# Timing of the deferred RoPE write-back for the second dilation group of head pair 1

A Trainium2 kernel in Tile, reviewed for correctness before it was run.

## The reference

~~~python
import jax
import jax.numpy as jnp
from jax import lax
import numpy as np
D_MODEL = 1024
BATCH = 1
SEQ = 512
DEPTH = 2
N_MIXERS = 2
N_ATTN_LAYERS = (DEPTH + 1) // 2
N_MLSTM_LAYERS = DEPTH // 2
DIL_CONFIGS = ((128, 1), (512, 4), (2048, 16))
N_GROUPS = len(DIL_CONFIGS)
ATTN_HEADS = 8
ATTN_HEAD_DIM = 128
ATTN_WIDTH = ATTN_HEADS * ATTN_HEAD_DIM
ATTN_IN_WIDTH = N_GROUPS * 3 * ATTN_WIDTH
ROT_DIM = ATTN_HEAD_DIM // 4
ROPE_THETA = 500000.0
BLOCK = 128
MLSTM_HEADS = 8
MLSTM_QK_DIM = D_MODEL // 2 // MLSTM_HEADS
MLSTM_V_DIM = D_MODEL // MLSTM_HEADS
QK_WIDTH = MLSTM_HEADS * MLSTM_QK_DIM
MLSTM_IN_WIDTH = 2 * QK_WIDTH + 2 * D_MODEL + 2 * MLSTM_HEADS
MLSTM_CHUNK = 64
CONV_WIDTH = 4
D_FF = -(-8 * D_MODEL // (3 * 256)) * 256
RMS_EPS = 1e-6
kernel_name = 'hybrid_dilated_attn_mlstm'
def rms_norm(x, g):
    xf = x.astype(jnp.float32)
    y = xf * lax.rsqrt(jnp.mean(xf * xf, axis=-1, keepdims=True) + RMS_EPS)
    return y.astype(x.dtype) * g.astype(x.dtype)
def apply_partial_rope(t, positions):
    half = ROT_DIM // 2
    inv_freq = ROPE_THETA ** (-jnp.arange(half, dtype=jnp.float32) * 2.0 / ROT_DIM)
    ang = positions.astype(jnp.float32)[..., None] * inv_freq
    cos = jnp.cos(ang)[:, :, None, :]
    sin = jnp.sin(ang)[:, :, None, :]
    tf = t.astype(jnp.float32)
    x1 = tf[..., :half]
    x2 = tf[..., half:ROT_DIM]
    out = jnp.concatenate([x1 * cos - x2 * sin, x2 * cos + x1 * sin, tf[..., ROT_DIM:]], axis=-1)
    return out.astype(t.dtype)
def banded_window_attention(q, k, v, window):
    *lead, L, hd = q.shape
    nb = -(-L // BLOCK)
    Lp = nb * BLOCK
    pad = [(0, 0)] * len(lead) + [(0, Lp - L), (0, 0)]
    def blocks(t):
        return jnp.pad(t, pad).reshape(*lead, nb, BLOCK, hd)
    def with_prev(t):
        prev = jnp.concatenate([jnp.zeros_like(t[..., :1, :, :]), t[..., :-1, :, :]], axis=-3)
        return jnp.concatenate([prev, t], axis=-2)
    qb = blocks(q)
    kk = with_prev(blocks(k))
    vv = with_prev(blocks(v))
    s = jnp.einsum('...iqd,...ikd->...iqk', qb, kk).astype(jnp.float32)
    blk = jnp.arange(nb)[:, None, None]
    a = jnp.arange(BLOCK)[None, :, None]
    c = jnp.arange(2 * BLOCK)[None, None, :]
    dist = a + BLOCK - c
    valid = (dist >= 0) & (dist <= window) & ((blk - 1) * BLOCK + c >= 0)
    s = jnp.where(valid, s, -jnp.inf)
    m = jnp.max(s, axis=-1, keepdims=True)
    p = jnp.exp(s - m)
    den = jnp.sum(p, axis=-1, keepdims=True)
    o = jnp.einsum('...iqk,...ikd->...iqd', (p / den).astype(v.dtype), vv)
    lse = (m + jnp.log(den))[..., 0]
    o = o.reshape(*lead, Lp, hd)[..., :L, :]
    lse = lse.reshape(*lead, Lp)[..., :L]
    return o, lse
def dilated_window_attention(q, k, v, window, dilation):
    B, S, H, hd = q.shape
    L = S // dilation
    def to_sub(t):
        return t.reshape(B, L, dilation, H, hd).transpose(0, 2, 3, 1, 4)
    o, lse = banded_window_attention(to_sub(q), to_sub(k), to_sub(v), window // dilation)
    o = o.transpose(0, 3, 1, 2, 4).reshape(B, S, H, hd)
    lse = lse.transpose(0, 3, 1, 2).reshape(B, S, H)
    return o, lse
def dilated_attention_mixer(xn, positions, w_in, w_out):
    B, S, _ = xn.shape
    proj = (xn @ w_in).reshape(B, S, N_GROUPS, 3, ATTN_HEADS, ATTN_HEAD_DIM)
    scale = ATTN_HEAD_DIM ** -0.5
    outs = []
    lses = []
    for g, (window, dilation) in enumerate(DIL_CONFIGS):
        q = apply_partial_rope(proj[:, :, g, 0], positions) * scale
        k = apply_partial_rope(proj[:, :, g, 1], positions)
        v = proj[:, :, g, 2]
        o, lse = dilated_window_attention(q, k, v, window, dilation)
        outs.append(o)
        lses.append(lse)
    wts = jax.nn.softmax(jnp.stack(lses), axis=0)
    o = jnp.einsum('gbsh,gbshd->bshd', wts.astype(xn.dtype), jnp.stack(outs))
    return o.reshape(B, S, ATTN_WIDTH) @ w_out
def causal_depthwise_conv(t, w, b):
    out = lax.conv_general_dilated(
        t, w[:, None, :].astype(t.dtype), window_strides=(1,),
        padding=[(CONV_WIDTH - 1, 0)], dimension_numbers=('NWC', 'WIO', 'NWC'),
        feature_group_count=t.shape[-1])
    return out + b.astype(t.dtype)
def mlstm_chunk_step(carry, xs):
    C, n, m = carry
    q, k, v, ig, lf = xs
    L = q.shape[2]
    b = jnp.cumsum(lf, axis=-1)
    causal = jnp.tril(jnp.ones((L, L), dtype=bool))
    dmat = jnp.where(causal, b[..., :, None] - b[..., None, :] + ig[..., None, :], -jnp.inf)
    inter = b + m[..., None]
    m_t = jnp.maximum(inter, jnp.max(dmat, axis=-1))
    w_intra = jnp.exp(dmat - m_t[..., None])
    w_inter = jnp.exp(inter - m_t)
    sm = w_intra * jnp.einsum('bhtd,bhsd->bhts', q, k)
    num = jnp.einsum('bhts,bhsv->bhtv', sm, v) + w_inter[..., None] * jnp.einsum('bhtd,bhdv->bhtv', q, C)
    den = jnp.sum(sm, axis=-1) + w_inter * jnp.einsum('bhtd,bhd->bht', q, n)
    h = num / jnp.maximum(jnp.abs(den), jnp.exp(-m_t))[..., None]
    b_last = b[..., -1]
    decay = b_last[..., None] - b + ig
    m_new = jnp.maximum(b_last + m, jnp.max(decay, axis=-1))
    ws = jnp.exp(decay - m_new[..., None])
    carry_scale = jnp.exp(b_last + m - m_new)
    C_new = carry_scale[..., None, None] * C + jnp.einsum('bhs,bhsd,bhsv->bhdv', ws, k, v)
    n_new = carry_scale[..., None] * n + jnp.einsum('bhs,bhsd->bhd', ws, k)
    return (C_new, n_new, m_new), h
def mlstm_chunkwise(q, k, v, ig, lf):
    B, H, S, dk = q.shape
    dv = v.shape[-1]
    nc = S // MLSTM_CHUNK
    def to_chunks(t):
        return jnp.moveaxis(t.reshape(B, H, nc, MLSTM_CHUNK, *t.shape[3:]), 2, 0)
    init = (jnp.zeros((B, H, dk, dv), jnp.float32), jnp.zeros((B, H, dk), jnp.float32),
            jnp.zeros((B, H), jnp.float32))
    _, h = lax.scan(mlstm_chunk_step, init,
                    (to_chunks(q), to_chunks(k), to_chunks(v), to_chunks(ig), to_chunks(lf)))
    return jnp.moveaxis(h, 0, 2).reshape(B, H, S, dv)
def mlstm_mixer(xn, w_in, conv_w, conv_b, ig_bias, fg_bias, head_gain, w_out):
    B, S, _ = xn.shape
    proj = xn @ w_in
    qk_pre = proj[..., :2 * QK_WIDTH]
    v = proj[..., 2 * QK_WIDTH:2 * QK_WIDTH + D_MODEL]
    o_pre = proj[..., 2 * QK_WIDTH + D_MODEL:2 * QK_WIDTH + 2 * D_MODEL]
    gates = proj[..., 2 * QK_WIDTH + 2 * D_MODEL:].astype(jnp.float32)
    qk = jax.nn.silu(causal_depthwise_conv(qk_pre, conv_w, conv_b))
    ig = gates[..., :MLSTM_HEADS] + ig_bias.astype(jnp.float32)
    lf = jax.nn.log_sigmoid(gates[..., MLSTM_HEADS:] + fg_bias.astype(jnp.float32))
    def heads(t, d):
        return t.reshape(B, S, MLSTM_HEADS, d).transpose(0, 2, 1, 3).astype(jnp.float32)
    q = heads(qk[..., :QK_WIDTH], MLSTM_QK_DIM)
    k = heads(qk[..., QK_WIDTH:], MLSTM_QK_DIM) * (MLSTM_QK_DIM ** -0.5)
    vh = heads(v, MLSTM_V_DIM)
    h = mlstm_chunkwise(q, k, vh, ig.transpose(0, 2, 1), lf.transpose(0, 2, 1))
    h = h.transpose(0, 2, 1, 3)
    h = h * lax.rsqrt(jnp.mean(h * h, axis=-1, keepdims=True) + RMS_EPS)
    h = h.reshape(B, S, D_MODEL).astype(xn.dtype) * head_gain.astype(xn.dtype)
    return (h * jax.nn.sigmoid(o_pre)) @ w_out
def swiglu(xn, w_in, w_out):
    gu = xn @ w_in
    return (jax.nn.silu(gu[..., :D_FF]) * gu[..., D_FF:]) @ w_out
def setup_inputs(seed: int = 0) -> dict:
    key = jax.random.key(seed)
    ks = jax.random.split(key, 20)
    def dense(k, shape, fan_in):
        return jax.random.normal(k, shape, jnp.float32) * (fan_in ** -0.5)
    def gain(k, shape):
        return 1.0 + 0.05 * jax.random.normal(k, shape, jnp.float32)
    x = jax.random.normal(ks[0], (BATCH, SEQ, D_MODEL), jnp.float32)
    offset = jax.random.randint(ks[1], (BATCH, 1), 0, 4096, dtype=jnp.int32)
    positions = offset + jnp.arange(SEQ, dtype=jnp.int32)[None, :]
    return {
        'x': x,
        'positions': positions,
        'attn_norm': gain(ks[2], (N_ATTN_LAYERS, D_MODEL)),
        'attn_w_in': dense(ks[3], (N_ATTN_LAYERS, D_MODEL, ATTN_IN_WIDTH), D_MODEL),
        'attn_w_out': dense(ks[4], (N_ATTN_LAYERS, ATTN_WIDTH, D_MODEL), ATTN_WIDTH),
        'mlstm_norm': gain(ks[5], (N_MLSTM_LAYERS, D_MODEL)),
        'mlstm_w_in': dense(ks[6], (N_MLSTM_LAYERS, D_MODEL, MLSTM_IN_WIDTH), D_MODEL),
        'mlstm_conv_w': dense(ks[7], (N_MLSTM_LAYERS, CONV_WIDTH, 2 * QK_WIDTH), CONV_WIDTH),
        'mlstm_conv_b': 0.02 * jax.random.normal(ks[8], (N_MLSTM_LAYERS, 2 * QK_WIDTH), jnp.float32),
        'mlstm_ig_bias': 0.1 * jax.random.normal(ks[9], (N_MLSTM_LAYERS, MLSTM_HEADS), jnp.float32),
        'mlstm_fg_bias': 3.0 + 0.1 * jax.random.normal(ks[10], (N_MLSTM_LAYERS, MLSTM_HEADS), jnp.float32),
        'mlstm_head_gain': gain(ks[11], (N_MLSTM_LAYERS, D_MODEL)),
        'mlstm_w_out': dense(ks[12], (N_MLSTM_LAYERS, D_MODEL, D_MODEL), D_MODEL),
        'ffn_norm': gain(ks[13], (DEPTH, D_MODEL)),
        'ffn_w_in': dense(ks[14], (DEPTH, D_MODEL, 2 * D_FF), D_MODEL),
        'ffn_w_out': dense(ks[15], (DEPTH, D_FF, D_MODEL), D_FF),
        'final_norm': gain(ks[16], (D_MODEL,)),
    }
def reference(x, positions, attn_norm, attn_w_in, attn_w_out, mlstm_norm, mlstm_w_in,
              mlstm_conv_w, mlstm_conv_b, mlstm_ig_bias, mlstm_fg_bias, mlstm_head_gain,
              mlstm_w_out, ffn_norm, ffn_w_in, ffn_w_out, final_norm):
    h = x
    for i in range(DEPTH):
        j = i // N_MIXERS
        if i % N_MIXERS == 0:
            h = h + dilated_attention_mixer(rms_norm(h, attn_norm[j]), positions,
                                            attn_w_in[j], attn_w_out[j])
        else:
            h = h + mlstm_mixer(rms_norm(h, mlstm_norm[j]), mlstm_w_in[j], mlstm_conv_w[j],
                                mlstm_conv_b[j], mlstm_ig_bias[j], mlstm_fg_bias[j],
                                mlstm_head_gain[j], mlstm_w_out[j])
        h = h + swiglu(rms_norm(h, ffn_norm[i]), ffn_w_in[i], ffn_w_out[i])
    return rms_norm(h, final_norm)
_drawn_inputs = setup_inputs
def setup_inputs(seed=0):
    import zlib
    import numpy as np
    out = dict(_drawn_inputs(seed))
    spreads = {}
    factors = {'attn_norm': 2.711,
     'mlstm_conv_b': 4.767,
     'mlstm_ig_bias': 200.0,
     'mlstm_fg_bias': 32.08,
     'mlstm_head_gain': 5.13}
    for name, (base, spread) in spreads.items():
        noise = np.random.default_rng([zlib.crc32(name.encode()), seed]).standard_normal(out[name].shape)
        drawn = base * np.exp(spread * noise) if base else spread * noise
        out[name] = jnp.asarray(drawn.astype(out[name].dtype))
    for name, factor in factors.items():
        out[name] = (out[name] * factor).astype(out[name].dtype)
    return out
~~~

## The kernel before

This version passed the check below.

Parts that the change does not touch are left out, as marked.

~~~python
import itertools
import math
from contextlib import ExitStack, nullcontext
import numpy as np
import concourse.bass as bass
import concourse.tile as tile
from concourse import mybir
from concourse._compat import with_exitstack
F32 = mybir.dt.float32
F32R = mybir.dt.float32r
I32 = mybir.dt.int32
AF = mybir.ActivationFunctionType
ALU = mybir.AluOpType
AX = mybir.AxisListType
P = 128
SEQ = 512
D = 1024
KC = D // P
TB = SEQ // P
HALF = SEQ // 2
HEADS = 8
D_FF = 2816
FC = D_FF // P
EPS = 1e-6
NEG = -1e30
QK_SCALE = 128.0 ** -0.5
TWO_PI = 2.0 * math.pi
ROUND = 1.5 * 2.0 ** 23
# ... lines 29 to 32 left out
RUN_AT = (1, (4, 4.5, 5, 7, 7, 8, 9), (14.4, 15.4), (4, 5, 4))
PRODUCTS_FROM = 1
FIRST_AT = (2, (4, 4.5, None, 7, 7, 8, 9)) + RUN_AT[2:]
LAST_AT = (2, (3,), (), (4, 4, 4))
STACK_AT = (9, 11, 15, 17)
HEAD_AT = ((9, 10, 12), (10, 11, 13), (12, 13, 15), (13, 14, 16), (15, 16, 18), (16, 17, 19), (18, 19, 21),
           (19, 20, 21))
LAST_OUTPUTS = {6: 22, 7: 23}
W_BUFS = 3
PAD, WIDE, NARROW, TOKENS = 64, (0, 0), (16, 48), (48, 48)
SPLITS = [(0, 0), (0, 1), (1, 0)]
K_ID, K_MB, K_INV, K_SGN, K_MT, K_MA, K_M1, K_M2, K_G, K_END = (
    0, 128, 132, 133, 134, 262, 518, 646, 774, 902)
def shape_constants():
# ... lines 47 to 59 left out
    c[:, K_INV] = np.tile(inv, 8)
# ... lines 61 to 67 left out
):
# ... lines 69 to 71 left out
    def pool(stack, name, **kw):
        return stack.enter_context(tc.tile_pool(name=name, bufs=1, **kw))
# ... lines 74 to 77 left out
    cst = cp.tile([P, K_MT], F32, name="cst")
    ident = cst[:, K_ID:K_ID + P]
    nc.sync.dma_start(cst, consts[:, :K_MT])
    ones = cp.tile([P, 1], F32, name="ones")
    nc.vector.memset(ones, 1.0)
    ones_r = cp.tile([P, P], F32R, name="ones_r")
    nc.vector.tensor_copy(ones_r, ones.to_broadcast([P, P]))
    idle_w = xp.tile([P, 2, SEQ], F32R, tag="x%d" % (KC - 1), name="idle_w")[:, 0]
    nc.vector.tensor_copy(idle_w, ones.to_broadcast([P, SEQ]))
    idle_ps = ps.tile([P, 512], F32, tag="t", name="idle", bufs=1)
# ... lines 88 to 91 left out
    cols = cp.tile([P, 80], F32, name="cols")
    rows = None
    row_of = {"attn": 0}
    def load_rows(pool_):
        nonlocal rows
        rows = pool_.tile([80 - KC, P], F32, name="rows")
# ... lines 98 to 107 left out
    def transpose_rows():
        tp = ps.tile([P, 512], F32, tag="t", name="rowsT", bufs=1)
# ... lines 110 to 115 left out
    order = itertools.count()
    def defer(n, fn):
        later.append((tick[0] + n, next(order), fn))
    def advance():
# ... lines 120 to 128 left out
    fence = [None]
    def last_on(engine):
        for ins in reversed(nc.cur_bb.bb.instructions):
            if ins.engine == engine:
                return ins
    def last_on_pe():
        return last_on(mybir.EngineType.PE)
    def run(*fns):
# ... lines 137 to 141 left out
        for ins in nc.cur_bb.bb.instructions[n0:]:
            if ins.engine == end.engine and ins is not end:
                tc.add_manual_dep(end, ins.name, mybir.DependencyInfo(
# ... lines 145 to 148 left out
    def acc_tile(name):
        return ps.tile([P, 512], F32, tag="acc", name=name, bufs=3)
    def rsqrt_newton(tp_pool, v, n, name, y=None):
        if y is None:
            y = tp_pool.tile([P, n], F32, tag="rs_y%d" % n, name=name + "_y", bufs=2)
        a = tp_pool.tile([P, n], F32, tag="rs_a%d" % n, name=name + "_a", bufs=2)
# ... lines 155 to 161 left out
    def load_chunk(src, shape, name):
        n = int(np.prod(shape[1:]))
        view = lambda t: t[:, :n].rearrange("p (a b) -> p a b", a=shape[1])
        raw = wp.tile([P, 1024], F32, tag="wraw", name=name + "_w", bufs=W_BUFS)
# ... lines 166 to 181 left out
    def weights_tiles(name, at=WIDE):
        return [wp.tile([P, 1024 + PAD], F32R, tag="w" + x, name=name + "_" + x[0], bufs=W_BUFS)[:, o:o + 1024]
                for x, o in zip(("hi", "lo"), at)]
    def split_chunk(chunk, at=WIDE):
        raw, n, view, name = chunk
        if spare and next(splits) % (W_BUFS + 1) == W_BUFS:
            hi, lo = [spare[0].tile([P, 1024], F32R, tag="w%s4" % x, name=name + "_" + x[0]) for x in ("hi", "lo")]
# ... lines 189 to 212 left out
    def x_tiles(name):
        parts = [xp.tile([P, 2, SEQ], F32R, tag="x%d" % i, name="%s_%s%d" % (name, "hl"[i % 2], i // 2))
# ... lines 215 to 277 left out
    def wide_chunk(parts, ch, name):
        w = 512 // len(parts)
        raw = wp.tile([P, 1024], F32, tag="wraw", name="%s_k%d_w" % (name, ch), bufs=W_BUFS)
# ... lines 281 to 303 left out
    def inverse_rms(v, name, box=None, then=None):
        r = npl.tile([P, TB], F32, tag="rtok", name=name + "r", bufs=2)
        rbc = npl.tile([P, SEQ], F32, tag="rbc", name=name + "rbc")
        parts = {}
        def finish():
            nc.vector.tensor_scalar(v, v, 1.0 / D, EPS, op0=ALU.mult, op1=ALU.add)
            rsqrt_newton(npl, v, TB, name + "r", r)
            rhl = npl.tile([P, 2, TB], F32R, tag="rhl", name=name + "rhl", bufs=2)
            nc.vector.tensor_copy(rhl[:, 0], r)
            nc.vector.tensor_tensor(rhl[:, 1], r, rhl[:, 0].bitcast(F32), op=ALU.subtract)
            for part in range(2):
                dg = parts[part] = npl.tile([P, SEQ], F32R, tag=("ssum", "sq")[part], name=name + "dg",
# ... lines 316 to 319 left out
        def hook():
            bp = ps.tile([P, 512], F32, tag="t", name=name + "bc", bufs=1)
# ... lines 322 to 334 left out
    h = [hp.tile([P, SEQ], F32, tag="h", name="h%d" % k, bufs=KC + 1) for k in range(KC)]
    def squares_of(name):
        ssum = npl.tile([P, SEQ], F32, tag="ssum", name=name + "ssum")
        def add(k):
            if k == 0:
                nc.scalar.activation(ssum, h[k], AF.Square)
            else:
                sq = npl.tile([P, SEQ], F32, tag="sq", name=name + "sq", bufs=2)
# ... lines 343 to 345 left out
    with ExitStack() as actx:
# ... lines 347 to 350 left out
        R = 32
        mask_part = cst[:, K_MB:K_MB + 4]
        acst = ap.tile([P, K_END - K_MA], F32, name="acst")
# ... lines 354 to 356 left out
        cosn = ap.tile([P, SEQ], F32, name="cosn")
        sinn = ap.tile([P, SEQ], F32, name="sinn")
        def place(tag, name, shape=(P, 2, SEQ), dtype=F32):
            return vp.tile(list(shape), dtype, tag=tag, name=name)
        posi = ap.tile([P, SEQ], I32, tag="rot", name="posi")
        nc.scalar.dma_start(posi.rearrange("(c r) s -> c r s", c=4)[:, 0], positions[0:1].to_broadcast([4, SEQ]))
        warm = cp.tile([P, 1], F32, name="warm")
# ... lines 364 to 391 left out
        def tok_tile(name):
            return ap.tile([P, 2, SEQ], F32, tag="qk", name=name, bufs=6)
        attn_rows = vp.tile([KC, P], F32, name="attn_rows")
        nc.gpsimd.dma_start(attn_rows, attn_norm.rearrange("a (r p) -> (a r) p", p=P))
        xtok = ap.tile([P, TB, D], F32, tag="heads", name="x_tok")
        raws = [wp.tile([P, 1024], F32, tag="wraw", name="first%d_w" % i, bufs=W_BUFS) for i in range(2)]
# ... lines 398 to 407 left out
        xps = {}
        def behind(fn, *args, engine=mybir.EngineType.PE):
            with tc.issue_after(last_on(engine)):
                fn(*args)
        def x_in(k):
            tag, bufs = banks[k]
            tp = xps[k] = ps.tile([P, 512], F32, tag=tag, name="xT%d" % k, bufs=bufs)
# ... lines 415 to 417 left out
        def gains():
            tp = ps.tile([P, 512], F32, tag="acc", name="arT", bufs=3)
# ... lines 420 to 427 left out
        facc = [ps.tile([P, 512], F32, tag="o", name="a0g0q_%d" % m, bufs=2) for m in range(2)]
# ... lines 429 to 445 left out
        ss2 = ap.tile([P, 2, TB], F32, name="x_ss")
# ... lines 447 to 451 left out
        ACT, DVE = mybir.EngineType.Activation, mybir.EngineType.DVE
        def both(fn, *args):
            with tc.issue_after(last_on(ACT)):
                behind(fn, *args, engine=DVE)
        def x_quarter(q):
            for k in (2 * q, 2 * q + 1):
                behind(x_in, k)
        rope_turns()
        with tc.issue_after(last_on(DVE)):
            behind(gains)
        behind(rope_angles, engine=DVE)
        both(x_quarter, 0)
        both(first_split, 0)
        behind(idle, 4)
        behind(first_mm, 0)
        both(x_keep, 0)
        both(x_keep, 1)
# ... lines 469 to 472 left out
        both(first_split, 2)
        behind(first_mm, 1)
        both(x_keep, 2)
        both(x_keep, 3)
        behind(squares, 0, engine=ACT)
        x_quarter(3)
        both(first_split, 3)
        behind(first_mm, 2)
        for ch in range(2):
            both(lambda: ready.append(split_chunk(weight_chunk(w_in, ch, D, 4, "a0g0k_k%d" % ch))))
        behind(squares, 1, engine=ACT)
        v = npl.tile([P, TB], F32, tag="rs_v4", name="xv", bufs=2)
        nc.vector.tensor_tensor(v, ss2[:, 0], ss2[:, 1], op=ALU.add)
        behind(first_mm, 3)
        box = {}
        rbc, rtok, bc_hook = inverse_rms(v, "x", box)
        behind(box["finish"], engine=DVE)
        both(lambda: ready.append(wide_chunk(v12_parts(0), 0, "a0g12v")))
        for k in range(4, 8):
            behind(x_keep, k, engine=ACT)
        defer(5, transpose_rows)
        def by_block(t):
            return t.rearrange("p (c b j) -> p b c j", c=4, b=TB)
# ... lines 496 to 509 left out
        def rope(qk, rot, blocks, first=0, end=4, direct=False):
# ... lines 511 to 521 left out
            nc.vector.tensor_tensor(a, a, sh, op=ALU.add)
            def back(by_pool=False):
                for q in range(first, end):
                    if by_pool and not blocks and q > 1:
# ... lines 526 to 533 left out
                    else:
                        nc.scalar.activation(halves(qk[q // 2][:R], q % 2), two_m(rot[0][quarter(q)]), AF.Copy)
            return back
        oD = dp.tile([HEADS - 2, P, SEQ], F32, name="oD")
        hD = dp.tile([KC, P, SEQ], F32, name="hD")
# ... lines 539 to 541 left out
        def keep_head(k, op):
            t = npl.tile([P, SEQ], F32, tag="sq", name="o_keep", bufs=2)
            nc.scalar.activation(t, op, AF.Copy)
            nc.gpsimd.dma_start(oD[k], t)
        def bring_heads():
            t = ap.tile([P, HEADS - 2, SEQ], F32, tag="heads", name="oT")
# ... lines 548 to 550 left out
            bring_some(slice(0, 4))
            defer(4, lambda: bring_some(slice(4, 6)))
        def keep_tokens():
            for k in range(KC):
                nc.gpsimd.dma_start(hD[k], h[k])
        def bring_tokens():
            for k in range(KC):
                h[k] = hp.tile([P, SEQ], F32, tag="h", name="h%d" % k, bufs=KC + 1)
                nc.sync.dma_start(h[k], hD[k])
        def attention_pair(pr, qks):
            nm = "a%d" % pr
            mx = ap2.tile([P, 2, 2, 4], F32, tag="mx", name=nm + "mx", bufs=2)
            nb = ap2.tile([P, 2, 2, 4], F32, tag="nb", name=nm + "nb", bufs=2)
            own = ap2.tile([P, 2, 2, 2, 4], F32, tag="own", name=nm + "own", bufs=2)
            oth = ap2.tile([P, 2, 2, 2, 4], F32, tag="oth", name=nm + "oth", bufs=2)
            p, p0, p12 = [], [], []
            pts, vt, weight = {}, [], []
            def places():
                p.extend(ap2.tile([P, 15, P], F32, tag="p", name="%sp%d" % (nm, i), bufs=4) for i in range(2))
                p0.extend(t[:, :7] for t in p)
                p12.extend(t[:, 7:] for t in p)
            def value_tiles():
                v0 = ap2.tile([P, TB, 256], F32, tag="v0", name=nm + "v0")
                v12 = ap2.tile([P, 2, TB, 256], F32, tag="v12", name=nm + "v12")
# ... lines 575 to 588 left out
            def score_bank(i, name):
                return ps.tile([P, 512], F32, tag="so"[i], name=name, bufs=2)
            def scores0(q, k):
                inner = True
                for i in range(2):
# ... lines 594 to 617 left out
                    elif inner:
                        behind(negate, 0, i, engine=DVE)
                        if i and pr:
                            held_exps.append(lambda i=i: exponentials(0, i, False))
# ... lines 622 to 633 left out
                else:
                    defer(1, lambda: behind(exps, engine=ACT))
            banks_ = {}
            def scores12(gs=(1, 2)):
# ... lines 638 to 691 left out
            def exchange():
                ex = ap2.tile([P, 2, 2, 2, 4, 4], F32, tag="ex", name=nm + "ex")
# ... lines 694 to 698 left out
                xps = ps.tile([P, 512], F32, tag="o", name=nm + "xps", bufs=2)
                nc.tensor.matmul(xps[:, :P], perm, ex.rearrange("p s o i b c -> p (s o i b c)"), start=True, stop=True)
                ex2 = ap2.tile([P, 8, 4, 4], F32, tag="ex2", name=nm + "ex2")
# ... lines 702 to 707 left out
            def joint():
                exchange()
                cf = ap2.tile([P, 16], F32, tag="cf", name=nm + "cf", bufs=2)
                ee = ap2.tile([P, 2, 16], F32, tag="ee", name=nm + "ee", bufs=2)
# ... lines 712 to 737 left out
            def transposes(i):
                t = ap2.tile([P, 4, 15, R], F32, tag="p", name=nm + "pB", bufs=4)
                nc.vector.transpose(t.rearrange("p b n i -> p n b i"), p[i])
                d = pts[i] = dp.tile([4, R, 4, 15 * R], F32, tag="d", name=nm + "pD", bufs=2)
# ... lines 742 to 744 left out
            def bring(i, queue=nc.gpsimd):
                pt = ap2.tile([P, 4, 15, R], F32, tag="p", name=nm + "pT", bufs=4)
                queue.dma_start(pt.rearrange("p a n i -> p (a n i)"), pts[i].rearrange("b j a x -> (b j) (a x)"))
                pts[i] = pt
            def values(i, out=None):
                pt = pts[i]
                hs = slice(i * P, (i + 1) * P)
                op = ps.tile([P, 512], F32, tag="o", name=nm + "o", bufs=2)
# ... lines 753 to 767 left out
            def weigh_second():
                with tc.issue_after(copied[0]) if copied[0] is not None else nullcontext():
                    weigh(1)
            rest = (joint, lambda: behind(weigh, 0, engine=DVE), lambda: transposes(0), lambda: bring(0), weigh_second, lambda: transposes(1),
                    lambda: bring(1))
            if pr == HEADS // 2 - 1:
# ... lines 774 to 786 left out
        QK_ORDER = ("P1", "P5", "P6", "P2", "P7", "P3", "P4")
# ... lines 788 to 791 left out
        def load_part(pr, g, key):
# ... lines 793 to 796 left out
            if (pr, g, key) == (1, 0, "W11"):
                t = ap.tile([P, 1024], F32, tag="rot", name="a1g0W11")
            elif pr == 0 and key == "W11":
                t = place(("w1", "s1")[g - 1], "a0g%dW11" % g, (P, 1024))
            else:
                pool_, tag, bufs = (ap2, "wa", 1) if key == "W11" else (wp, "wraw", W_BUFS)
                t = pool_.tile([P, 1024], F32, tag=tag, name="a%dg%d%s" % (pr, g, key), bufs=bufs)
# ... lines 804 to 843 left out
        def qk_unit(pr, g, qk, then=None):
# ... lines 845 to 860 left out
            def finish(name):
                nonlocal rot, vu
                if name == "P5":
                    vu = ap.tile([P, 2, SEQ], F32, tag="vu", name=nm + "vu")
# ... lines 865 to 872 left out
                elif name in ("P2", "P4"):
                    th = int(name == "P4")
                    src = acc[target[name]]
                    if th == 0:
                        if g == 0:
                            rot = [npl.tile([P, SEQ], F32, tag=tag, name="rot") for tag in ("rbc", "ssum")]
                        else:
                            t = ap.tile([P, 2, SEQ], F32, tag="rot", name="rot")
# ... lines 881 to 898 left out
            for n, name in enumerate(QK_ORDER):
# ... lines 900 to 933 left out
                if pr == 0:
                    if g == 1:
                        if n == 0:
                            renew(range(4, 8))
                        elif n < 3:
                            sum_of("S%d" % (n + 2))
                        elif n == 6:
                            back = rope(qk, rot, False)
                            defer(1, lambda: behind(back, engine=ACT))
                            for key, hf in (("W11", 1), ("W12", 0), ("W12", 1), ("W22", 0), ("W22", 1)):
                                behind(load_block, 0, key, hf, engine=mybir.EngineType.SP)
                    elif n == 6:
                        postponed.append(lambda: rope(qk, rot, False)())
                    if n in (1, 5):
                        advance()
                    continue
                if g == 2 and n == 2:
                    feed.ahead = 2
                if n == 6:
                    with behind_scores() if g == 2 else nullcontext():
                        back = rope(qk, rot, g == 0)
                    if g == 0:
                        defer(1, lambda: back(True))
                    elif g == 2:
                        ahead_of_splits[0] = last_on(DVE)
                        while held_maxima:
                            behind(held_maxima.pop(0), engine=DVE)
                            ahead_of_splits[0] = last_on(DVE)
                        back(True)
                        ahead_of_casts[0] = last_on(ACT)
                    else:
                        defer(1 + (pr == 1), lambda: behind(back, engine=ACT))
                if g == 2 and n == 5:
                    late[0] = last or by_products(pr + 1, 0)
                    feed.fill(feed.ahead + 1)
                    late[0] = False
                if n in (1, 3, 5, 6):
                    advance()
                if n == 6 and then is not None:
                    then()
                if n:
                    late[0] = pr > 0 and g == 1 and n == 3
                    feed.fill(feed.ahead + ((pr, g, n) != (1, 2, 1)))
                    late[0] = False
                if g == 1 and name == "P7":
                    while behind_seventh:
                        with tc.issue_after(differences[0]):
                            behind_seventh.pop(0)()
            while held_exps:
                behind(held_exps.pop(0), engine=ACT)
                ahead_of_casts[0] = last_on(ACT)
            if pr:
                feed.ahead = 3
        def project_pair(pr, qks, then=None):
            nm = "a%d" % pr
            for g in range(3):
                base = g * 3 * D + pr * 256
                qk = []
                qks.append(qk)
                box = []
                if by_products(pr, g):
                    qk.extend(tok_tile("%sg%d_%s" % (nm, g, "qk"[part])) for part in range(2))
                    qk_unit(pr, g, qk, then if g == 0 else None)
                    continue
                def rot(box=box):
                    if not box:
                        if pr:
                            box.extend(npl.tile([P, SEQ], F32, tag=tag, name="rot") for tag in ("rbc", "ssum"))
                        else:
                            t = ap.tile([P, 2, SEQ], F32, tag="rot", name="rot")
                            box.extend((t[:, 0], t[:, 1]))
                    return box
                for part in range(2):
# ... lines 1007 to 1017 left out
                    if pr == 0 and g == 0 and part == 0:
                        def first_evac(evac=evac):
                            bc_hook()
                            for m in range(2):
                                evac(m, facc[m])
                        defer(1, first_evac)
                    else:
                        project(pair, w_in, base + part * D, KC, evac, "%sg%d%s" % (nm, g, "qk"[part]), ready=feed,
                                amid=pr > 0 and part == 1)
                    qk.append(t)
                    if part == 1:
                        turn = lambda qk=qk, rot=rot, g=g: rope(qk, rot(), g == 0)
                        back = turn()
                        defer(1, (lambda back=back: back(True)) if pr else lambda back=back: behind(back, engine=ACT))
                if g == 0 and then is not None:
                    then()
# ... lines 1034 to 1047 left out
        S = {}
        def xblock(t, kh, i):
            return xn[2 * kh + i][:, :, t * HALF:(t + 1) * HALF]
        def split_sum(name, raw):
# ... lines 1052 to 1058 left out
            for i in range(2):
                hi, lo = (hp.tile([P, 2, HALF], F32R, tag="h", name="%s%s%d" % (name, x, i), bufs=KC + 1) for x in "hl")
# ... lines 1061 to 1070 left out
        def sum_of(name):
            nonlocal heads_s
            if name == "S1":
                heads_s = ap.tile([P, 4, 4, HALF], F32R, tag="heads", name="S12")
# ... lines 1075 to 1082 left out
        def first_values():
            for n, fn in enumerate((lambda: normalize(range(4)), lambda: normalize(range(4, 8)),
                                    lambda: sum_of("S1"), lambda: sum_of("S2"))):
                defer(n + 1, fn)
            defer(1, keep_tokens)
            defer(4, lambda: renew(range(4)))
            behind(load_block, 0, "W11", 0, engine=mybir.EngineType.SP)
            accs = [ps.tile([P, 512], F32, tag=tag, name="a0g12v", bufs=2) for tag in "ssoo"]
            stage = [place("w%d" % (6 + i), "a0v%d" % i) for i in range(2)]
# ... lines 1092 to 1098 left out
            for hf in range(2):
                behind(load_block, 0, "W21", hf, engine=mybir.EngineType.SP)
        heads_s = None
        vD = {key: dp.tile([SEQ, 512], F32, name="vD_" + key) for key in ("a0", "g0a", "g0b", "g1m", "g2m")}
        v_cols = lambda key: w_in[:, (3 * int(key[1]) + 2) * D + {"a": 0, "b": 512, "m": 256}[key[2]]:][:, :512]
        UNITS = [["g0a", "g0b"], ["g1m", "g2m"]]
        ORDER = ("P1", "P5", "P2", "P6", "P7", "P3", "P4")
        TAGS = {"W11": ("w0", "w1"), "W12": ("w2", "w3"), "W22": ("w4", "w5"), "W21": ("w6", "w7")}
        blocks = [{} for _ in UNITS]
        two_k = lambda t: t.rearrange("p (k n) -> p k n", k=2)
        def load_block(u, key, hf):
            if u >= len(UNITS):
                return
            if key == "W11" and u % 2:
                t = wp.tile([P, 1024], F32, tag="wraw", name="v%dW11_%d" % (u, hf), bufs=W_BUFS)
# ... lines 1114 to 1146 left out
        def values_phase():
            bank = lambda tag, name: [ps.tile([P, 512], F32, tag=tag, name=name, bufs=3 if tag == "acc" else 2)
# ... lines 1149 to 1159 left out
            def finish(u, name):
# ... lines 1161 to 1164 left out
                elif name == "P5":
                    out["v5"] = ap.tile([P, 2, SEQ], F32, tag="vu", name=nm + "v5")
# ... lines 1167 to 1180 left out
                else:
                    t = (ap.tile([P, 2, SEQ], F32, tag="vu", name=nm + "c21") if u == len(UNITS) - 1 else
# ... lines 1183 to 1237 left out
        ap2.tile([P, 8], F32, name="gap2")
# ... lines 1239 to 1241 left out
        def follow(todo, at):
            scores12_, rest, values, load = todo[1:5]
            for g in range(3):
                defer(at[3][g], lambda g=g: load(g))
            defer(at[0], lambda: run(scores12_ if at is not LAST_AT else lambda: scores12_((2,))))
            for n, fn in zip(at[1], rest):
                if n is None:
                    behind_seventh.append(fn)
                else:
                    defer(n, lambda fn=fn: run(fn) if fn is rest[0] else fn())
            for i in range(len(at[2])):
                defer(at[2][i], lambda i=i: run(lambda: values(i)))
        for pr in range(1, HEADS // 2):
            qks = []
            following = attention_pair(pr, qks)
            follow(todo, RUN_AT if pr > 1 else FIRST_AT)
            project_pair(pr, qks, lambda fn=following[0]: defer(SCORES0_AT, lambda: run(fn)))
            todo = following
        last_values, last_bring = todo[3], todo[6]
# ... lines 1261 to 1266 left out
        project_tokens_wide(pair, v12_parts(3), [acc_tile("a3g12v"), ps.tile([P, 512], F32, tag="t", name="a3g12v", bufs=1),
# ... lines 1268 to 1270 left out
        for k in range(4):
            with behind_scores() if k > 1 else nullcontext(), behind_factors() if k > 1 else nullcontext():
                split_act(pair[0][k], pair[1][k], o_head(k), None)
        behind(todo[7], engine=DVE)
        def add_to_h(c):
            def evac(m, acc):
# ... lines 1277 to 1282 left out
        acc = [[acc_tile("awo0_%d" % m) for m in range(2)],
               [ps.tile([P, 512], F32, tag="s", name="awo1_%d" % m, bufs=2) for m in range(2)],
               [acc_tile("awo2_0"), ps.tile([P, 512], F32, tag="t", name="awo2_1", bufs=1)]]
# ... lines 1286 to 1317 left out
    def norm(key, k0, name, ssum=None, wait=1):
# ... lines 1319 to 1326 left out
        v = npl.tile([P, TB], F32, tag="rs_v4", name=name + "v", bufs=2)
        box = {}
        def sums():
            sp = ps.tile([P, 512], F32, tag="t", name=name + "ss", bufs=1)
# ... lines 1331 to 1335 left out
        rbc, r, hook = inverse_rms(v, name, box)
        defer(wait, sums)
        return pair, rbc, r, hook
    PRODUCTS = (("A11", "B11"), ("S1", "T1"), ("S2", "T2"), ("A12", "B21"), ("S3", "T3"), ("S4", "B22"), ("A22", "T4"))
    PLAIN = 4
    AHEAD = 2
    def ffn_in(layer, fp, pair, rbc, hook, following, hid, during):
        wi = ffn_w_in[layer]
        banks = itertools.cycle(("acc", "acc", "acc", "s", "s", "o", "o"))
        def bank(name):
            tag = next(banks)
            return ps.tile([P, 512], F32, tag=tag, name=name, bufs=3 if tag == "acc" else 2)
        def place(i, name, dtype):
            p, tag = (xp, "x%d" % (i - 3)) if 3 <= i < 11 else (fp, "hid%d" % i)
            return p.tile([P, 2, SEQ], dtype, tag=tag, name="f%d%s%d" % (layer, name, i))
        def hidden(i):
            return place(i, "hid", F32)
        def temp(tag, name, bufs=1):
            return fp.tile([P, SEQ], F32, tag=tag, name=name, bufs=bufs)
        def op_tile(i, name):
            return fp.tile([P, 4, HALF], F32R, tag="op%d" % i, name="f%d%s" % (layer, name))
# ... lines 1357 to 1366 left out
        def normalized():
            xs = [fp.tile([P, 4, SEQ], F32, tag="w8", name="f%dx%d" % (layer, i), bufs=2) for i in range(2)]
# ... lines 1369 to 1376 left out
            raw["T1"] = fp.tile([P, 4, HALF], F32, tag="t1", name="f%dt1" % layer)
# ... lines 1378 to 1397 left out
        STEPS = 2
# ... lines 1399 to 1433 left out
        def weights_of(j):
            nm = "f%dj%d" % (layer, j)
            s = (j - PLAIN) // 2
            if s % 2 == 0:
                pairs_of.append(fp.tile([P, 2, 1024], F32, tag="w8", name=nm + "_w8", bufs=2))
            w = {"A11": hidden(j // 2).rearrange("p k n -> p (k n)"), "A21": pairs_of[-1][:, s % 2]}
            for key in ("A22", "A12"):
                w[key] = wp.tile([P, 1024], F32, tag="wraw", name=nm + key, bufs=W_BUFS)
            for key in ("A11", "A21", "A22", "A12"):
                half, ch = int(key[1]) - 1, int(key[2]) - 1
                c0 = half * D_FF + j * P
                with ExitStack() as behind:
                    for ins in loads.get(s - 1, ()):
                        behind.enter_context(tc.issue_after(ins))
                    nc.sync.dma_start(w[key].rearrange("p (k n) -> p k n", k=4),
                                      wi[ch * 4 * P:(ch + 1) * 4 * P, c0:c0 + 256].rearrange("(k p) n -> p k n", p=P))
# ... lines 1450 to 1455 left out
            w["own"] = fp.tile([P, 1024], F32, tag="t1", name=nm + "S")
# ... lines 1457 to 1540 left out
    def output_products(layer, fp, wo, sums_of_rows):
        UNITS = 5
        narrow = NARROW if sums_of_rows else WIDE
        TAIL = 3
        REST = range(2 * UNITS, FC // 2)
        hid, ops, whl, sums, tw, w8 = [], {}, {}, [], [], []
        PARTS = ("P1", "P2", "P5", "P6", "P7", "P3", "P4")
        ROWS = ({"P2": (1, 0), "P7": (1, 1), "P4": (1, 1)} if sums_of_rows else
# ... lines 1549 to 1553 left out
        def split_operand(name, u, src):
            i = UNITS * (PARTS.index(name) % 3) + u
            nm = "f%d%s_%d" % (layer, name, u)
            if i < 2 * len(PRODUCTS):
                t = fp.tile([P, 2, 2, HALF], F32R, tag="op%d" % i, name=nm)
                hi, lo = t[:, 0], t[:, 1]
            else:
                hi, lo = [fp.tile([P, 2, HALF], F32R, tag="gu0", name=nm, bufs=3) for _ in range(2)]
# ... lines 1562 to 1567 left out
        def load_first_sum(u):
# ... lines 1569 to 1571 left out
            parts = [(p.tile([P, 1, 512], F32, tag=tg, name="f%dS1_%d" % (layer, u), bufs=bufs), slice(k, k + 1))
# ... lines 1573 to 1587 left out
        def prepare_product(name, u):
# ... lines 1589 to 1596 left out
            if name == "P1":
                if u < 4:
                    if u % 2 == 0:
                        w8.append(fp.tile([P, 2, 1024], F32, tag="w8", name="f%dT%d" % (layer, u), bufs=2))
                    tw.append(w8[-1][:, u % 2])
                else:
                    tw.append(fp.tile([P, 1024], F32, tag="t1", name="f%dT%d" % (layer, u)))
# ... lines 1604 to 1652 left out
        def prepare_rest(n, pi):
            if pi not in ops:
                two = lambda name, *tags: [fp.tile([P, SEQ], F32R, tag=tg, name="f%dh%s%d" % (layer, name, pi), bufs=bufs)
# ... lines 1656 to 1662 left out
            if sums_of_rows and n == second:
                view = lambda t: t.rearrange("p (k n) -> p k n", k=2)
                raw = fp.tile([P, 1024], F32, tag="t1", name=nm + "_w")
                nc.sync.dma_start(view(raw), weight_rows(pi, n))
                t = fp.tile([P, 2, 1024], F32R, tag="w8", name=nm + "_hl", bufs=2)
# ... lines 1668 to 1671 left out
            elif n == second:
                raw, _, view, _ = load_chunk(weight_rows(pi, n), [P, 2, 512], nm)
                parts = whl[n, pi] = [[fp.tile([P, SEQ], F32R, tag="sums", name=nm + "_" + x, bufs=UNITS - 1)
# ... lines 1675 to 1680 left out
        def during(j, i):
            u = j // 2 - (FC // 2 - UNITS)
            if i == 1 and 0 <= u < UNITS:
                p, tag, bufs = (fp, "sums", UNITS - 1) if u < UNITS - 1 else (npl, "ssum", 1)
                sums.append(p.tile([P, 2, HALF], F32, tag=tag, name="f%dS%d" % (layer, u), bufs=bufs))
# ... lines 1686 to 1728 left out
    with ExitStack() as fctx:
# ... lines 1730 to 1732 left out
        F = [[ps.tile([P, 512], F32, tag=tag, name="fo%d" % n, bufs=3 if tag == "acc" else 2 - (tag == "t"))
# ... lines 1734 to 1750 left out
        def natural(k, acc):
            t = hp.tile([P, SEQ], F32, tag="h", name="hn%d" % k, bufs=KC + 1)
# ... lines 1753 to 1777 left out
    with ExitStack() as mctx:
        mp = pool(mctx, "mlstm")
        mdp = pool(mctx, "scratchm", space=bass.MemoryType.DRAM)
        R = 32
        H = HEADS
        blk = lambda t: t.rearrange("p (b s) -> p b s", b=TB)
        FB = 32 * (TB - 1) + H
        qk_of = [mp.tile([P, 2, SEQ], F32, tag="mqk%d" % p, name="mqk%d" % p) for p in range(KC // 2)]
        qk = [qk_of[k // 2][:, k % 2] for k in range(KC)]
        pre = [mp.tile([P, SEQ + 3], F32, name="pre%d" % i) for i in range(2)]
# ... lines 1788 to 1793 left out
        def convolve(c):
            for m in range(2):
                j = 2 * c + m
                u = mp.tile([P, SEQ], F32, tag="conv", name="conv%d" % j, bufs=2)
# ... lines 1798 to 1802 left out
        vaug = mp.tile([P, TB, H, P + 1], F32, tag="vaug", name="vaug")
# ... lines 1804 to 1814 left out
        graw = mp.tile([P, KC, 2 * H], F32, name="graw")
        nc.scalar.dma_start(graw, w_in2[:, 3 * D:3 * D + 2 * H].rearrange("(k p) n -> p k n", p=P))
        bias2 = mp.tile([H, 2], F32, name="gbias")
        nc.scalar.dma_start(bias2[:, 0:1], mlstm_ig_bias.rearrange("o h -> h o"))
        nc.scalar.dma_start(bias2[:, 1:2], mlstm_fg_bias.rearrange("o h -> h o"))
        mask_causal_t = mp.tile([P, P], F32, name="mask_causal_t")
        nc.sync.dma_start(mask_causal_t, consts[:, K_MT:K_MA])
        sel = mp.tile([P, H, P], F32R, name="sel")
        nc.gpsimd.memset(sel.bitcast(F32), 0.0)
        gacc = acc_tile("gates")
        def gates():
            gh = wp.tile([P, 1024 + PAD], F32R, tag="whi", name="gates_h", bufs=W_BUFS)[:, :1024]
# ... lines 1827 to 1838 left out
        fblk = mp.tile([FB, P], F32, name="fblk")
        eblk = mp.tile([FB, P], F32, name="eblk")
        zblk = mp.tile([FB, P], F32, name="zblk")
        z2blk = mp.tile([FB, P], F32, name="z2blk")
        nc.gpsimd.memset(fblk, 0.0)
        ys = mp.tile([P, H, SEQ], F32, name="y")
# ... lines 1845 to 1848 left out
        mneg = mp.tile([P, SEQ], F32R, name="mneg")
        nc.gpsimd.memset(mneg.bitcast(F32), 0.0)
        base = tick[0]
        wide = [ps.tile([P, 512], F32, tag=tag, name="mv0", bufs=2) for tag in "soso"]
# ... lines 1853 to 1897 left out
        brow = [mp.tile([P, TB - kb, P], F32, tag="e%d" % kb, name="brow%d" % kb, bufs=2)[:H] for kb in range(TB)]
        bcol = mp.tile([P, npair + TB, H], F32, name="bcol")
# ... lines 1900 to 1910 left out
        def exponents():
            tp = ps.tile([P, 512], F32, tag="t", name="bT", bufs=1)
# ... lines 1913 to 1918 left out
        gains = [hp.tile([P, SEQ], F32, tag="h", name="mgain0", bufs=KC + 1),
                 npl.tile([P, SEQ], F32, tag="ssum", name="mgain1")]
# ... lines 1921 to 1924 left out
        def stack(p):
            places = [mp.tile([P, 2, SEQ], F32R, tag=x, name="%s%d" % (x, p), bufs=2) for x in ("ks", "qs", "ql")]
# ... lines 1927 to 1940 left out
        def decay(hh):
            nm = "m%d" % hh
            nb = ps.tile([P, 512], F32, tag="t", name=nm + "nb", bufs=1)
            nc.tensor.matmul(nb, sel[:, hh, :], mneg, start=True, stop=True)
            tmp = mp.tile([P, TB, P], F32, tag="dtmp", name=nm + "d", bufs=2)
            nc.vector.tensor_tensor(tmp, blk(nb), mask_causal_t.unsqueeze(1).to_broadcast([P, TB, P]), op=ALU.add)
            es = decays[hh] = []
            for kb in range(TB):
                e = mp.tile([P, SEQ - kb * P], F32, tag="e%d" % kb, name=nm + "e", bufs=2)
# ... lines 1950 to 1955 left out
        def scores(hh):
# ... lines 1957 to 1959 left out
            for kb, e in enumerate(sms[hh]):
                w = SEQ - kb * P
                sp = ps.tile([P, 512], F32, tag="s", name=nm + "s", bufs=2)
# ... lines 1963 to 1966 left out
        def numerators(hh):
            nm = "m%d" % hh
            sm = sms[hh]
            num = [ps.tile([P, 512], F32, tag="o", name=nm + "num", bufs=2) for _ in range(2)]
# ... lines 1971 to 1977 left out
            rr = mp.tile([P, TB], F32, tag="rr", name=nm + "rr", bufs=2)
            aa = mp.tile([P, TB], F32, tag="aa", name=nm + "aa", bufs=2)
            s2 = mp.tile([P, TB], F32, tag="s2", name=nm + "s2", bufs=2)
# ... lines 1981 to 1986 left out
            for qb in range(TB):
                junk = mp.tile([P, P], F32, tag="junk", name=nm + "j", bufs=2)
# ... lines 1989 to 1993 left out
            yt = mp.tile([P, SEQ], F32, tag="yt", name=nm + "yt", bufs=2)
# ... lines 1995 to 2001 left out
            turned = npl.tile([P, SEQ], F32, tag="sq", name=nm + "yB", bufs=2)
            nc.vector.transpose(turned.rearrange("p (c i) -> p c i", i=R), yt.rearrange("p (c i) -> p c i", i=R))
            d = mdp.tile([P, SEQ], F32, tag="yD", name=nm + "yD", bufs=3)
# ... lines 2005 to 2009 left out
        def outputs(hh):
            tp = ps.tile([P, 512], F32, tag="t", name="m%dyT" % hh, bufs=1)
# ... lines 2012 to 2014 left out
        def at_tick(t, fn):
            defer(base + t - tick[0], fn)
        at_tick(8, exponents)
        for p, t in enumerate(STACK_AT):
# ... lines 2019 to 2029 left out
        tc.add_manual_dep(firsts[2], ends["mv3"].name, mybir.DependencyInfo(
            mybir.DependencyClass.NoSync, mybir.DependencyReason.DATA), reason="order")
        w_o = mlstm_w_out[0]
        Q_ORDER = ("P1", "P5", "P2", "P6", "P7", "P3", "P4")
# ... lines 2034 to 2045 left out
        def place(tag, name):
            return mp.tile([P, 1024], F32, tag=tag, name=name, bufs=2)
# ... lines 2048 to 2055 left out
        def other_weights():
            t = mp.tile([P, 4, 1024], F32, tag="vaug", name="oraw2")
# ... lines 2058 to 2074 left out
        def operand(name, src, at, ks=slice(0, 4)):
            if name not in ops:
                ops[name] = [p.tile([P, 4, HALF], F32R, tag=tag, name="y%s%s" % (name, x))
# ... lines 2078 to 2107 left out
        for c in range(KC // 2):
            def evac(m, acc, c=c):
                j = 2 * c + m
                t = mp.tile([P, SEQ], F32, tag="conv", name="og%d" % j, bufs=2)
# ... lines 2112 to 2123 left out
        def new_bank(key, u):
            tag, bufs = tags[key]
            banks[key, u] = ps.tile([P, 512], F32, tag=tag, name="mwo%s%d" % (key, u), bufs=bufs)
# ... lines 2127 to 2130 left out
        def onto_by_dma(u, i, t, bank, tag, scale):
            kept = mp.tile([P, 2, HALF], F32, tag=tag, name="o%s%d" % (tag, u), bufs=2)
# ... lines 2133 to 2173 left out
    with ExitStack() as fctx:
        fp = pool(fctx, "ffn1")
        dp = pool(fctx, "scratch1", space=bass.MemoryType.DRAM)
        R = 32
        hid, operands, prepare, work = output_products(1, fp, ffn_w_out[1], False)
        hD = [dp.tile([SEQ, SEQ], F32, name="hD%d" % n) for n in range(2)]
        def residual(k):
            t = npl.tile([P, SEQ // R, R], F32, tag="sq", name="hB%d" % k, bufs=2)
# ... lines 2182 to 2186 left out
        def during(j, i):
            if i == 3 and (j - PLAIN) // 2 < KC:
                behind(residual, ((j - PLAIN) // 2 + 4) % KC, engine=mybir.EngineType.DVE)
            operands(j, i)
        ffn_in(1, fp, pair, rbc, hook, prepare, hid, during)
        ht = {}
        for n in (1, 0):
            for tb in range(TB):
                t = ht[tb, n] = hp.tile([P, SEQ], F32, tag="h", name="ht%d_%d" % (tb, n), bufs=KC + 1)
                nc.gpsimd.dma_start(t, hD[n][tb * P:(tb + 1) * P, :])
        gbc = []
        def load_gains():
            for n, tag in enumerate(("rbc", "ssum")):
                gbc.append(npl.tile([P, 512], F32, tag=tag, name="gbc"))
# ... lines 2201 to 2211 left out
        fss = fp.tile([P, TB, 3], F32, name="fss")
        fpre, fv, fr, fa = (fp.tile([P, TB], F32, name="f" + n) for n in ("pre", "v", "r", "a"))
        nc.gpsimd.memset(fss, 0.0)
        def bank(tag, name):
            return ps.tile([P, 512], F32, tag=tag, name="fin" + name, bufs={"acc": 3, "t": 1}.get(tag, 2))
# ... lines 2217 to 2225 left out
        def output(tb, n, acc, part, cs=slice(0, 512)):
            t = ht[tb, n][:, cs]
            nc.vector.tensor_tensor(t, acc[:, cs], t, op=ALU.add)
            junk = npl.tile([P, SEQ], F32, tag="sq", name="fsq", bufs=2)
            nc.scalar.activation(junk[:, cs], t, AF.Square, accum_out=fss[:, tb, part:part + 1])
        def finished_half(tbs):
            for tb in tbs:
                t = ht[tb, 1]
                junk = npl.tile([P, SEQ], F32, tag="sq", name="fsq", bufs=2)
# ... lines 2235 to 2263 left out
        LAST = 128
        tiles = [(c11[0], 0, slice(0, 512)), (c11[1], 1, slice(0, 512)), (p4[0], 2, slice(0, 512)),
                 (p4[1], 3, slice(0, 512 - LAST)), (rest_of, 3, slice(512 - LAST, 512))]
        def after(engine, fn):
            with tc.issue_after(last_on(engine)):
                return fn()
        def newton(tb):
# ... lines 2271 to 2280 left out
        def ends(acc, tb, cs):
            DVE_, ACT_ = mybir.EngineType.DVE, mybir.EngineType.Activation
            rows = slice(tb * P, (tb + 1) * P)
            t0 = ht[tb, 0]
            if tb == TB - 2:
                output(tb, 0, acc, 2)
                scaled = hp.tile([P, SEQ], F32, tag="h", name="hlast", bufs=KC + 1)
# ... lines 2288 to 2340 left out
_INS = ['x', 'positions', 'attn_norm', 'attn_w_in', 'attn_w_out', 'mlstm_norm', 'mlstm_w_in',
        'mlstm_conv_w', 'mlstm_conv_b', 'mlstm_ig_bias', 'mlstm_fg_bias', 'mlstm_head_gain',
        'mlstm_w_out', 'ffn_norm', 'ffn_w_in', 'ffn_w_out', 'final_norm']
def kernel(**inputs):
# ... lines 2345 to 2350 left out
    for name, a in feed:
        arrays[f"in_{name}_dram"] = a
        args.append(nc.dram_tensor(f"in_{name}_dram", a.shape, mybir.dt.from_np(a.dtype), kind="ExternalInput").ap())
    args.append(nc.dram_tensor("out_0_dram", (1, SEQ, D), F32, kind="ExternalOutput").ap())
# ... lines 2355 to 2359 left out
~~~

## The change

In the attention projections, the rotated rows of q and k are worked on in a small `rot` tile and copied back into the token tiles by `back`, which is traced some ticks later so that ScalarE can do more urgent work first. For pair 1's middle group this copy was already held one tick longer than for the other pairs. The change holds it one tick longer again, so that it runs further into the products of the third group. The group's scores are not taken until the next pair, so the copy has slack.

~~~diff
--- before.py
+++ after.py
@@ -961,9 +961,9 @@
                             ahead_of_splits[0] = last_on(DVE)
                         back(True)
                         ahead_of_casts[0] = last_on(ACT)
                     else:
-                        defer(1 + (pr == 1), lambda: behind(back, engine=ACT))
+                        defer(1 + 2 * (pr == 1), lambda: behind(back, engine=ACT))
                 if g == 2 and n == 5:
                     late[0] = last or by_products(pr + 1, 0)
                     feed.fill(feed.ahead + 1)
                     late[0] = False
~~~

## The check

The check is the build for the chip, then a run in the instruction-level simulator with its race detector on. The run must end, and the outputs must be finite and agree with the reference within bounds. The ways it can end:

A. it passes
B. a data race: two accesses to the same memory (SBUF, PSUM or DRAM) that nothing orders, a PSUM bank conflict among them
C. a semaphore race: a wait that different increments can meet, or an increment or clear that is not ordered with a wait and can change what the wait sees
D. deadlock or hang: instructions wait on each other for ever, whether the build finds the cycle, the simulator stops, or the run times out
E. NaN or inf turns up in an output or on the way
F. wrong values: finite, but they differ from the reference by more than the check allows
G. a read of memory that was never written or still holds another tile's data, or an access out of bounds
H. the build refuses the kernel: no space, an operand or instruction that the hardware rules do not allow, or a check of the builder such as low-precision accumulation
I. the chip stops the program with an error

## The review, before the run

**What moves.** Only `pr == 1, g == 1` is affected. `1 + (pr == 1)` gave 2 ticks and `1 + 2 * (pr == 1)` gives 3. For every other pair the value is still 1. `back` is local to one `qk_unit` call, so the lambda binds the right closure.

**Counting ticks.** A unit with `pr > 0` advances at `if n in (1, 3, 5, 6)`. The `defer` at n = 6 stands before that iteration's `advance()`. The body of `advance` is not shown. If it increments and then runs what is due, the ticks fall as follows:
- One tick is g1's n = 6.
- Two ticks is g2's n = 1 (P5).
- Three ticks is g2's n = 3, which is P2 in `QK_ORDER`.

So `back` used to be traced at P5 of the third group and is now traced at the end of P2's iteration.

**Consumers of the result.** `back` fills `qk[...][:R]` of group 1. Pair 1's `scores12` goes through `follow(todo, RUN_AT ...)`, called only before pair 2. The copy is still traced before it, so neither unrotated nor unwritten rows are read. The `qk` tag has six slots for the six tiles of a pair, so pair 2's tiles come later.

**The source tile.** This is the doubtful place. For g = 1 and g = 2, `rot` is `ap.tile([P, 2, SEQ], F32, tag="rot", name="rot")`, and pool `ap` has `bufs=1`. There is one slot. Group 2's tile is created in `finish("P2")`, at n = 3. `finish` must run inside its own iteration, because at n = 6 `rope` needs P4's result at once. Before the change, all readers of group 1's `rot` were traced by n = 1, ahead of group 2's first write. Now group 2's first write is traced first and group 1's last reads follow it.

That order alone is not wrong, because the new write waits until the old tile is released and the release counts every accessor. But the reads are pinned by `behind(back, engine=ACT)`, which orders them after the last ScalarE instruction traced so far. That now includes whatever `finish("P2")` put on ScalarE. `src = acc[target[name]]` is a PSUM bank, and plain copies in this kernel are mostly `nc.scalar.activation(..., AF.Copy)`.

If such a copy fills group 2's `rot`, the waits form a cycle:
- The new write needs the slot, so it waits for the old tile's release.
- The release waits for `back`.
- `back` is ordered behind the new write on the same engine.

The Trainium skill's page "TensorE: Matmul & The Clock Gate" gives ScalarE a strict FIFO queue, so no run-time order could break this cycle. The build would find it.

**What would save it.** There are three ways out:
- VectorE alone makes the write into the new `rot`, and ScalarE in `finish("P2")` does nothing that depends on it. `back` can then be scheduled first.
- `finish` lags by one product.
- `advance` runs due work before it increments. The earlier version would then already have crossed P2 and passed.

The lines that decide this are left out.

**Checked and found safe.**
- Group 0's `rot` lies in the `npl` tags `rbc` and `ssum`, so it does not share this slot.
- `a1g0W11` takes the `rot` slot for g = 0 and is written before group 1's `rot`.
- No matmul flags, PSUM banks, shapes or dtypes change.
- Semaphores are generated from the traced accesses. For this copy, a reordered trace shows up as a wait, not as a race.
- The arithmetic is unchanged, so numerics do not move unless data are read out of order, and that was excluded above.

The place that deserves the least trust is the single-slot `rot` tag together with the ScalarE pin on `back`.

A 0.40, B 0.01, C 0.01, D 0.52, E 0.01, F 0.02, G 0.01, H 0.02, I 0.00

Forecast: D

## The result

The version deadlocked.

~~~text
DeadlockException: Deadlock detected!
Tile h1_4738 (needed by I-4739, InstDMACopy from kernel.py::559) is waiting for a slot of tag 'h' of pool 'h' (bufs=9); all of that tag's slots are held by S3h0_734, S3h1_738, S3l0_735, S3l1_739, S4h0_776, S4h1_780, S4l0_777, S4l1_781, h0_4736.
Tile a1v0_2910 (needed by I-2912, InstDMACopy from kernel.py::583) is waiting for a slot of tag 'v0' of pool 'attn2' (bufs=1); all of that tag's slots are held by a0v0_2018.
Tile a1v12_2911 (needed by I-2916, InstDMACopy from kernel.py::588) is waiting for a slot of tag 'v12' of pool 'attn2' (bufs=1); all of that tag's slots are held by a0v12_2019.
Tile rot_2448 (needed by I-2449, InstActivation from kernel.py::852) is waiting for a slot of tag 'rot' (without tag= or offset=, a tile's tag is its name) of pool 'attn' (bufs=1); all of that tag's slots are held by rot_2198.
Tile a2g0W21_2459 (needed by I-2460, InstDMACopy from kernel.py::805) is waiting for a slot of tag 'wraw' of pool 'w' (bufs=3); all of that tag's slots are held by a1g2W21_2172, a2g0W12_2366, a2g0W22_2422.
Tile a2g1W11_2605 (needed by I-2606, InstDMACopy from kernel.py::805) is waiting for a slot of tag 'wa' of pool 'attn2' (bufs=1); all of that tag's slots are held by a2g0W11_2325.
If the tiles on a line above must be live at the same time, raise bufs= for their tag or give some of them another tag.
  line 2355, in kernel: with _tile.TileContext(nc) as tc:
~~~

## The repair

A later version passed the same check. Against the failing version:

~~~diff
--- before.py
+++ after.py
@@ -956,19 +956,19 @@
                         defer(1, lambda: back(True))
                     elif g == 2:
                         ahead_of_splits[0] = last_on(DVE)
                         while held_maxima:
                             behind(held_maxima.pop(0), engine=DVE)
                             ahead_of_splits[0] = last_on(DVE)
                         back(True)
                         ahead_of_casts[0] = last_on(ACT)
                     else:
-                        defer(1 + 2 * (pr == 1), lambda: behind(back, engine=ACT))
+                        defer(1, lambda: behind(back, pr == 1, engine=ACT))
                 if g == 2 and n == 5:
                     late[0] = last or by_products(pr + 1, 0)
                     feed.fill(feed.ahead + 1)
                     late[0] = False
                 if n in (1, 3, 5, 6):
                     advance()
                 if n == 6 and then is not None:
                     then()
                 if n:
~~~

## Why

**The fault.** `defer(1 + 2 * (pr == 1), lambda: behind(back, engine=ACT))` moves pair 1's middle-group copy from two ticks after `rope` to three. Two things make that tick too late.
- The source tile has one slot. `t = ap.tile([P, 2, SEQ], F32, tag="rot", name="rot")` comes from a pool with `bufs=1`, and groups 1 and 2 both take it.
- `behind(..., engine=ACT)` orders the copy after the last ScalarE instruction traced so far.

**The ticks.** A unit with `pr > 0` calls `advance()` at n in 1, 3, 5 and 6. The `defer` stands before the call at n = 6. If `advance` increments and then runs what is due, two ticks end at group 2's n = 1 (P5) and three at its n = 3 (P2). P2 is where group 2's `rot` is made. This reading fits both runs: two ticks passed, three deadlocked.

**Which tiles.** The message names rot_2448, first written by I-2449, an InstActivation at line 852, and rot_2198 as the holder. Line 852 lies in the gap 845 to 860, just after `def qk_unit`.
- rot_2198 is numbered after a1g2W21_2172 and rot_2448 before a2g1W11_2605.
- Among tiles called `rot` in pool `attn`, that span admits pair 1's group 1 and then its group 2. Group 0's `rot` is in `npl`. This assumes weights are loaded in group order.

**The cycle, in code order.** The holder rot_2198 is written first, the waiter I-2449 comes next, and the last readers of rot_2198, in `back`, come after that.
1. I-2449 waits for the slot of rot_2198.
2. That slot is free only once all accessors of rot_2198 are done, and `back` is among them.
3. `back` is ordered behind the latest ScalarE instruction, which is I-2449 or one traced after it.

At two ticks the copy was traced before I-2449, so step 3 pointed at older work.

**The other lines of the message.** The waits for `h`, `v0`, `v12`, `wraw` and `wa` belong to a token tile brought back by `bring_tokens`, pair 1's values and pair 2's weights, all numbered after I-2449. They read as work stalled behind the cycle. Their chains pass through omitted lines and are not traced here.

**The repair.** `defer(1, ...)` is the cure. The copy is traced ahead of group 2's first write to `rot`, so its ScalarE edge cannot reach I-2449. It removes the cycle and does not merely quiet the check.

The new argument `pr == 1` reaches `back` as `by_pool`. With `blocks` false for group 1, the test `if by_pool and not blocks and q > 1:` sends two of the four quarters down another branch, by its name to GpSimd. That is a matter of load: the version before the change passed at two ticks without it. One tick without it for pair 1 is not run.

**Not settled.** It is not shown which ScalarE instruction `last_on(ACT)` returned. If it was later than I-2449, the link back to I-2449 lies in omitted lines. The body of `advance` is also not shown. A second `rot` slot, as the message suggests, is not run, and nothing shows that it would fit.

## On a chip

The build stops, so no program reaches a chip. If this order were emitted with one slot, ScalarE would wait at I-2449 for a copy standing behind it in its own queue. The Trainium skill's page on the TensorE clock gate calls that queue strict FIFO, so the chip would hang; this is not run.

## The review in hindsight

The forecast was right, and so was the mechanism. The deciding step was placing three events in code order: group 2's first write to `rot` now comes before `back` is traced, and `back` is then pinned by `engine=ACT` behind that write. Counting the ticks to "the end of P2's iteration" made this possible, because it showed that one more tick crosses the line where the single slot is taken again.

The message confirms the point left open. The first write to the new `rot` is an InstActivation, so the way out in which "VectorE alone makes the write into the new `rot`" does not exist. That line was not visible to the review, and keeping 0.40 for a pass reflects it.

The third way out was not independent of the first. With `finish` running in its own iteration, an `advance` that runs due work before incrementing would have put the passing version's copy after P2 with the same pin. That version passed, so the third way out could hold only if the write into the new `rot` was harmless, as in the first.

## What to carry to other kernels

When a deferred step is moved later, find the tile it reads, the number of slots of that tag, and the place where the next tile of the tag is first written. With one slot, the last read must be traced before that write, or at least be free to be scheduled before it. An explicit "issue after the last instruction on this engine" can remove that freedom, because its target changes with the tick at which it is evaluated and may be that write or work that depends on it. Count ticks across the loop boundary: here two passed and three deadlocked.
